# A change to a kernel

A Trainium2 kernel in raw Bass. Each change is traced through the code before it is run; then its result is given, and at the end why.

## The inputs

From the reference program:

~~~python
D_MODEL = 1024
BATCH = 1
SEQ = 1024
DEPTH = 1
D_HEAD = 64
N_HEADS_TOTAL = D_MODEL // D_HEAD
D_MIX = N_HEADS_TOTAL * D_HEAD
N_HEADS_DSA = N_HEADS_TOTAL // 2
N_HEADS_FOX = N_HEADS_TOTAL - N_HEADS_DSA
N_IDX_HEADS = 4
D_IDX = 64
TOP_K_MAX = 256
ROPE_THETA = 500000.0
ROT_DIM = D_HEAD // 4
ROT_DIM_IDX = D_IDX // 4
D_FF = ((8 * D_MODEL // 3 + 255) // 256) * 256
BLOCK_Q_FOX = 128
BLOCK_Q_DSA = 64
N_MOD = 6
RMS_EPS = 1e-6
SPLIT_SIZES = (
    N_HEADS_DSA * D_HEAD,
    N_HEADS_DSA * D_HEAD,
    N_HEADS_DSA * D_HEAD,
    N_IDX_HEADS * D_IDX,
    D_IDX,
    N_IDX_HEADS,
    N_HEADS_FOX * D_HEAD,
    N_HEADS_FOX * D_HEAD,
    N_HEADS_FOX * D_HEAD,
    N_HEADS_FOX,
)
D_IN = int(sum(SPLIT_SIZES))
SPLIT_POINTS = [int(v) for v in np.cumsum(SPLIT_SIZES)[:-1]]
kernel_name = "hymba_dsa_fox_adaln_block"
_drawn_inputs = setup_inputs
def setup_inputs(seed: int = 0) -> dict:
    key = jax.random.key(seed)
    ks = jax.random.split(key, 16)
    f32 = jnp.float32
    nrm = lambda k, shape, s: jax.random.normal(k, shape, f32) * s
    x = jax.random.normal(ks[0], (BATCH, SEQ, D_MODEL), f32)
    c = jax.random.normal(ks[1], (BATCH, D_MODEL), f32)
    offset = jax.random.randint(ks[2], (BATCH, 1), 0, 1024, dtype=jnp.int32)
    positions = (offset + jnp.arange(SEQ, dtype=jnp.int32)[None, :]).astype(jnp.int32)
    return {
        "x": x,
        "c": c,
        "positions": positions,
        "ada_w": nrm(ks[3], (DEPTH, D_MODEL, N_MOD * D_MODEL), 0.5 * D_MODEL ** -0.5),
        "ada_b": nrm(ks[4], (DEPTH, N_MOD * D_MODEL), 0.02),
        "norm_attn_g": 1.0 + nrm(ks[5], (DEPTH, D_MODEL), 0.02),
        "w_in": nrm(ks[6], (DEPTH, D_MODEL, D_IN), D_MODEL ** -0.5),
        "b_forget": 2.0 + nrm(ks[7], (DEPTH, N_HEADS_FOX), 0.5),
        "dsa_norm_g": 1.0 + nrm(ks[8], (DEPTH, N_HEADS_DSA * D_HEAD), 0.02),
        "fox_norm_g": 1.0 + nrm(ks[9], (DEPTH, N_HEADS_FOX * D_HEAD), 0.02),
        "w_out": nrm(ks[10], (DEPTH, D_MIX, D_MODEL), D_MIX ** -0.5),
        "norm_ffn_g": 1.0 + nrm(ks[11], (DEPTH, D_MODEL), 0.02),
        "w_gate": nrm(ks[12], (DEPTH, D_MODEL, D_FF), D_MODEL ** -0.5),
        "w_up": nrm(ks[13], (DEPTH, D_MODEL, D_FF), D_MODEL ** -0.5),
        "w_down": nrm(ks[14], (DEPTH, D_FF, D_MODEL), D_FF ** -0.5),
        "final_norm_g": 1.0 + nrm(ks[15], (D_MODEL,), 0.02),
    }
def setup_inputs(seed=0):
    import zlib
    import numpy as np
    out = dict(_drawn_inputs(seed))
    spreads = {}
    factors = {'norm_attn_g': 4.594,
     'dsa_norm_g': 8.0,
     'fox_norm_g': 8.0,
     'norm_ffn_g': 8.0,
     'final_norm_g': 2.867}
    for name, (base, spread) in spreads.items():
        noise = np.random.default_rng([zlib.crc32(name.encode()), seed]).standard_normal(out[name].shape)
        drawn = base * np.exp(spread * noise) if base else spread * noise
        out[name] = __import__('jax').numpy.asarray(drawn.astype(out[name].dtype))
    for name, factor in factors.items():
        out[name] = (out[name] * factor).astype(out[name].dtype)
    return out
~~~

## The kernel

This version passes the check below. Parts that the changes do not touch are left out, as marked.

~~~python
from contextlib import ExitStack
import numpy as np
import concourse.bass as bass
from concourse import mybir
F32 = mybir.dt.float32
F32R = mybir.dt.float32r
I32 = mybir.dt.int32
ALU = mybir.AluOpType
ACT = mybir.ActivationFunctionType
P = 128
SEQ = 1024
D = 1024
# ... lines 13 to 70 left out
                order.append(("tile", ch, t))
            order += between.get((ch, t), [])
    return order
PROJ_ORDER = proj_order()
RMAGIC = 1.5 * 2.0 ** 23
PI_IN = 3.1415925
INV_FREQ = np.float32(THETA) ** (-np.arange(0, ROT, 2, dtype=np.float32) / ROT)
TWO_PI_A = 6.28125
TWO_PI_B = float(np.float32(round((2 * np.pi - 6.28125) * 2 ** 20) / 2 ** 20))
TWO_PI_C = float(2 * np.pi - 6.28125 - round((2 * np.pi - 6.28125) * 2 ** 20) / 2 ** 20)
ROPE_STEPS = 19
CHOICE_TILES = ((), (1, 2, 6, 7), (1, 2, 6, 7))
CHOICE_LATE = {TT * hd + t: 1 for hd, tiles in enumerate(CHOICE_TILES) for t in tiles}
MOD_TILES = {hd: (6, 7) if hd < 6 else (1, 2, 6, 7) for hd in (*range(4, 12), 13)}
MOD_AT = [(hd, t) for hd, tiles in MOD_TILES.items() for t in tiles]
MOD_SLOT = [n % 2 if n < 4 else (n + 2) % 4 if n < 28 else 2 + n % 2 for n in range(4 * KT)]
MOD_PREV = [max((m for m in range(n) if MOD_SLOT[m] == MOD_SLOT[n]), default=None) for n in range(4 * KT)]
MOD_USES = [MOD_SLOT[:n + 1].count(MOD_SLOT[n]) for n in range(4 * KT)]
MOD_BASE = (0, 0, 2, 2)
V_PARTS = 4
V_HEADS = {5: 2, 9: 3}
WO_HEAD = [12, 12, 13, 13, 13, 14, 14, 14]
WO_LAST = (0, 1)
Y_GROUPS = [(k, half) for ks in (range(KT // 2, KT), range(KT // 2)) for half in range(2) for k in ks]
CHOICE_OPS = 8
CHOICE_EARLY = 5 * CHOICE_OPS
MOD_UNITS = [12 * TT + 4, 12 * TT + 5, 13 * TT + 4, 13 * TT + 5, 14 * TT + 3, 14 * TT + 4, 14 * TT + 5, 14 * TT + 6]
MOD_GROUP = (0, 1, 4, 5, 6, 7, 2, 3)
MOD_NEEDS = {0: 8, 1: 8, 2: 32, 3: 32, 4: 16, 5: 16, 6: 24, 7: 24}
TURNED = (1, 2, 4, 5)
VALUES = (3, 6)
QK_BASE = {1: 0, 2: 1, 4: 2, 5: 3}
ANGLE_UNITS = [TT + 5, TT + 6, 2 * TT + 5, 2 * TT + 6]
ROPE_HEADS = (4, 5, 6)
REPS = P // HALF
PAIRS = FT // 2
FORMS = ["2", "4", "3", "5", "1", "6", "7"]
N_FORM = len(FORMS)
LEFT = {"1": ((0, 0), (1, 1), 1), "2": ((1, 0), (1, 1), 1), "3": ((0, 0), None, 0), "4": ((1, 1), None, 0),
        "5": ((0, 0), (0, 1), 1), "6": ((1, 0), (0, 0), -1), "7": ((0, 1), (1, 1), -1)}
COPIES = {"2": 2, "4": 3, "3": 4, "5": 4, "1": 4, "6": 4, "7": 4}
COMBINED = {"2": 0, "4": 1, "3": 2, "5": 4, "1": 6, "6": 7, "7": 8}
def products():
    order = []
    for i in range(PAIRS):
        if i == 0:
            for first, last in ((0, 2), (2, 4), (4, 5), (5, 6), (6, N_FORM)):
                for mat in range(2):
                    order += [(i, mat, f) for f in FORMS[first:last]]
        else:
            for mat in range(2):
                order += [(i, mat, f) for f in FORMS]
    return order
SEQ_FF = products()
AT_FF = {key: m for m, key in enumerate(SEQ_FF)}
# ... lines 126 to 134 stand in the diff
DOWN_RAW_A = 6
DOWN_RAW_B = 6
GU_SUM = {"2": ("12", "22", 1), "7": ("21", "22", -1), "1": ("11", "22", 1), "5": ("11", "21", 1), "6": ("12", "11", -1)}
GU_ORDER = list(GU_SUM)
GU_ALONE = {"4": ("22", 3), "3": ("11", 4)}
RIGHT = {"1": ((0, 0), (1, 1), 1), "2": ((0, 0), None, 0), "3": ((0, 1), (1, 1), -1), "4": ((1, 0), (0, 0), -1),
         "5": ((1, 1), None, 0), "6": ((0, 0), (0, 1), 1), "7": ((1, 0), (1, 1), 1)}
DOWN_SUMS = [m for m in range(N_DOWN) if RIGHT[DOWN[m // PAIRS]][1]]
GA_BASE = 4 * [16] + 2 * [8 * (N_PROJ - PIECES)]
GB_BASE = 4 * [32] + 2 * [8 * KT]
GB_TARGET = []
for _m in range(N_DOWN):
    GB_TARGET.append((GB_TARGET[_m - DOWN_RAW_B] if _m >= DOWN_RAW_B else GB_BASE[_m]) + (32 if _m in DOWN_SUMS else 16))
GU_BASE = dict(zip(DOWN, 2 * [8 * (NC - 1) * TT] + [16 * MOD_SLOT.count(0), 16 * MOD_SLOT.count(1)] + 2 * [32 * V_PARTS] + [16]))
def done_first(t):
    return slice(BANK, D) if t < TT // 2 else slice(0, BANK)
def done_last(t):
    return slice(0, BANK) if t < TT // 2 else slice(BANK, D)
DOWN_BY_V = [m for m in DOWN_SUMS if m % PAIRS % 3 == 1]
SEM_USED = 1
COPIED_OUT = {0: (2, 2), 1: (9, 1), 3: (13, 1)}
LATE_DOWN = 4
def halves(n):
    return [(b, min(BANK, n - b)) for b in range(0, n, BANK)]
def transposes_plan():
    order = []
    for s in range(UNITS + 2):
        hd, t = divmod(s, TT)
        if s in ANGLE_UNITS:
            order.append(("C", ANGLE_UNITS.index(s)))
        if s in MOD_UNITS:
            order.append(("M", MOD_GROUP[MOD_UNITS.index(s)]))
        if s >= 2:
            order += [("T", s - 2, b) for b in range(len(halves(P * ((s - 2) % TT + 1))))]
    return order
def build(nc, x, c, positions, ada_w, ada_b, norm_attn_g, w_in, b_forget, dsa_norm_g, fox_norm_g,
          w_out, norm_ffn_g, w_gate, w_up, w_down, final_norm_g, out):
    x, c, positions, out = x[0], c[0], positions[0], out[0]
    ada_w, ada_b, w_in, w_out = ada_w[0], ada_b[0], w_in[0], w_out[0]
    w_gate, w_up, w_down = w_gate[0], w_up[0], w_down[0]
    qk_dram = nc.dram_tensor("qk_scratch", (len(TURNED), GW, SEQ), F32, kind="Internal").ap()
    v_dram = nc.dram_tensor("v_scratch", (len(VALUES), SEQ, GW), F32, kind="Internal").ap()
    cum_dram = nc.dram_tensor("cum_scratch", (2, NH, SEQ), F32, kind="Internal").ap()
    x1_dram = nc.dram_tensor("x1_scratch", (SEQ, D), F32, kind="Internal").ap()
    g2_dram = nc.dram_tensor("g2_scratch", (1, D), F32, kind="Internal").ap()
    gu_dram = nc.dram_tensor("gu_scratch", (len(DOWN), PAIRS, P, BANK), F32, kind="Internal").ap()
    plan = transposes_plan()
    group_no = {g: n for n, g in enumerate(plan)}
    with ExitStack() as ctx:
        def sem(name):
            return ctx.enter_context(nc.semaphore(name))
        def alloc(stack, name, shape, dt=F32):
            return stack.enter_context(nc.sbuf_tensor(name, shape, dt))
        def at(kb, name, shape, dt=F32):
            with ExitStack() as s:
                if kb:
# ... lines 191 to 276 left out
        WS = [at(kb, f"WS{i}", [P, 2, KT // 2, P], F32R) for i, kb in enumerate((104, 108, 112, 116, 16, 20, 24))]
        WSf = [at(kb + 2, f"WSf{i}", [P, KT // 2, P]) for i, kb in enumerate((104, 108, 112, 116, 16, 20, 24))]
# ... lines 279 to 295 left out
        def mod_weights(n):
            slot = MOD_SLOT[n]
            return (adar, adax)[slot // 2][:, slot % 2, :]
# ... lines 299 to 405 left out
        ws_sum = sem("ws_sum")
        ws_hi = sem("ws_hi")
        ws_ready = sem("ws_ready")
        ws_low_v = mod1_ok
        pr_pe = sem("pr_pe")
# ... lines 411 to 425 left out
        def low_done(engine, m):
            by_v = sum(e <= m for e in DOWN_BY_V)
# ... lines 428 to 450 left out
        def _(sp):
# ... lines 452 to 516 left out
            for ch in range(1, NC):
# ... lines 518 to 531 left out
                for t in range(TT):
# ... lines 533 to 537 left out
                    else:
                        dst = v_dram[VALUES.index(ch), t * P:(t + 1) * P, :]
# ... lines 540 to 568 left out
            for hd in range(2 * NH - 2):
# ... lines 570 to 589 left out
                    for i, dst in enumerate((g1b[0:1, :], mod23[0:1, 0, :], mod23[0:1, 1, :], g2b[0:1, :])):
                        sp.dma_start(dst, ada_b[(2 + i) * D:(3 + i) * D].rearrange("(a n) -> a n", a=1)
                                     ).then_inc(mod_bias_in, 16)
                part = 0
                while n_mod < sum(h <= hd + 1 for h, _ in MOD_AT):
                    load_mod(n_mod)
                    n_mod += 1
                    if hd in V_HEADS and part < V_PARTS:
                        load_values(V_HEADS[hd], part)
                        part += 1
            for k in range(4, KT):
                load_out(k)
            sp.wait_ge(pv_pe, UNITS)
            def load_ff(i, mat, n):
                col = (2 * i + n) * P
                src = (w_gate, w_up)[mat][:, col:col + P].rearrange("(k p) n -> p k n", p=P)
                sp.dma_start(rawf[mat][n][:], src).then_inc(rawf_in[mat][n], 16)
            load_ff(0, 0, 1)
            load_ff(0, 0, 0)
            sp.wait_ge(tp_ev, group_no[("M", 3)] + 1)
            sp.dma_start(g2_dram, g2b[0:1, :]).then_inc(g2_out, 16)
            for t in range(TT):
                if t % 4 == 0:
                    sp.wait_ge(yt_pe, 12 + t)
                sp.dma_start(O[:, t, :], x[t * P:(t + 1) * P, :]).then_inc(x_tile[t], 16)
            sp.wait_ge(g2_out, 16)
            load_ff(0, 1, 1)
            for t in range(TT):
                sp.wait_ge(x1_ok, 2 * t + 2)
                sp.dma_start(x1_dram[t * P:(t + 1) * P, :], O[:, t, :]).then_inc(x_tile[t], 16)
            sp.wait_ge(h2_pe, 2 * TT)
            load_ff(0, 1, 0)
            def load_down(m):
                form, j = DOWN[m // PAIRS], m % PAIRS
                if m >= DOWN_RAW_A:
                    sp.wait_ge(ga_lo, m - DOWN_RAW_A + 1)
                elif m == 0:
                    sp.wait_ge(x_lo, 3)
                elif m == 3:
                    sp.wait_ge(pr_pe, len(SEQ_FF))
                sp.wait_ge(gu_out[form], GU_BASE[form] + 16 * (j + 1))
                sp.dma_start(rawa[m % DOWN_RAW_A][:], gu_dram[int(form) - 1, j]).then_inc(ga_in[m % DOWN_RAW_A], 16)
                if m >= DOWN_RAW_B:
                    low_done(sp, m - DOWN_RAW_B)
                elif m in (0, 2):
                    sp.wait_ge(ws_ready, ws_count(AT_FF[PAIRS - 1, m // 2, FORMS[-1]]))
                for e, part in enumerate(RIGHT[form][0:2]):
                    if part:
                        row, col = (2 * j + part[0]) * P, part[1] * BANK
                        sp.dma_start(rawb[m % DOWN_RAW_B][:, e, :],
                                     w_down[row:row + P, col:col + BANK]).then_inc(gb_in[m % DOWN_RAW_B], 16)
            def store_sums(i):
                for e, f in enumerate(GU_ORDER):
                    sp.wait_ge(gs_ok, len(GU_ORDER) * i + e + 1)
                    sp.dma_start(gu_dram[int(f) - 1, i], GS[f][:]).then_inc(gu_out[f], 16)
            for i in range(PAIRS):
                for mat in range(2):
                    if i + 1 < PAIRS:
                        sp.wait_ge(ws_ready, ws_count(AT_FF[i, mat, FORMS[-1]]))
                        for n in (1, 0):
                            load_ff(i + 1, mat, n)
                    if mat == 0 and i >= 1:
                        store_sums(i - 1)
                if i == PAIRS - 1:
                    for m in range(DOWN_RAW_A):
                        load_down(m)
                for f, (q, e) in GU_ALONE.items():
                    sp.wait_ge(mul_ok, 4 * i + e)
                    sp.dma_start(gu_dram[int(f) - 1, i], Cu[q][:]).then_inc(gu_out[f], 16)
            for m in range(DOWN_RAW_A, N_DOWN):
                load_down(m)
                if m == 8:
                    store_sums(PAIRS - 1)
                step, rest = divmod(m - PAIRS, 2)
                if rest == 0 and 0 <= step < TT:
                    sp.wait_ge(x_tile[step], 48)
                    sp.dma_start(x1s[step // 4][:, step % 4, :], x1_dram[step * P:(step + 1) * P, :]).then_inc(x1_in, 16)
                if m == 2 * PAIRS + 6:
                    sp.dma_start(g2r[:], g2_dram.to_broadcast([P, D])).then_inc(g2_out, 16)
                if m == 4 * PAIRS:
                    sp.dma_start(fgr[:], final_norm_g.rearrange("(a n) -> a n", a=1).to_broadcast([P, D])).then_inc(fgain_in, 16)
            for t in range(TT - 1):
                sp.wait_ge(fin_ok, t + 1)
                sp.wait_ge(fin_half, SEM_USED + t + 1)
                sp.dma_start(out[t * P:(t + 1) * P, :], x1s[t // 4][:, t % 4, :]).then_inc(out_done, 16)
            sp.wait_ge(fin_half, SEM_USED + TT)
            sp.dma_start(out[(TT - 1) * P:TT * P, 0:BANK], x1s[1][:, TT // 2 - 1, 0:BANK]).then_inc(out_done, 16)
            sp.wait_ge(fin_ok, TT)
            sp.dma_start(out[(TT - 1) * P:TT * P, BANK:D], x1s[1][:, TT // 2 - 1, BANK:D]).then_inc(out_done, 16)
            sp.wait_ge(out_done, 16 * (TT + 1))
        @block.gpsimd
        def _(pool):
            pool.memset(ident[:], 0.0).then_inc(const_st, 1)
            pool.memset(ones[:], 1.0).then_inc(const_st, 1)
            pool.memset(causal[:], BIG).then_inc(const_st, 1)
            pool.memset(epsc[:], EPS).then_inc(const_st, 1)
            pool.memset(sel[:, 0:sel_off(FIRST_TOPK)], 0.0).then_inc(const_st, 1)
            pool.wait_ge(const_st, 5)
            pool.affine_select(out=ident[:], in_=ident[:], compare_op=ALU.not_equal, fill=1.0, base=0,
                               pattern=[[-1, P]], channel_multiplier=1).then_inc(const_ok, 1)
            pool.affine_select(out=tri[:], in_=ones[:], compare_op=ALU.is_ge, fill=0.0, base=0,
                               pattern=[[1, P]], channel_multiplier=-1).then_inc(const_ok, 1)
            pool.affine_select(out=causal[:], in_=causal[:], compare_op=ALU.is_gt, fill=0.0, base=0,
                               pattern=[[1, P]], channel_multiplier=-1).then_inc(const_ok, 1)
            pool.wait_ge(const_ok, 3)
            for t in range(FIRST_TOPK):
                o = sel_off(t) + t * P
                pool.tensor_copy(sel[:, o:o + P], causal[:]).then_inc(const_ok, 1)
            def split(n, hi, lo, src, inc=1, rounded=False):
                if not rounded:
                    pool.tensor_copy(hi, src).then_inc(w_hi, inc)
                pool.wait_ge(w_hi, n + 1)
                return pool.tensor_tensor(lo, src, hi.bitcast(F32), ALU.subtract)
            for n in range(N_PROJ):
                ch = n // PIECES
                w = IDXW if ch == 0 else GW
                if ch == 0:
# ... lines 707 to 725 left out
            def prepare(hd):
# ... lines 727 to 736 left out
                pool.tensor_tensor(low, Kd[b][rows, :], KA[i][rows, :].bitcast(F32), ALU.subtract).then_inc(k_lo, 1)
            def rotate(part):
# ... lines 739 to 746 left out
                    for i in range(2):
                        pool.tensor_tensor(RX[i][:], RX[i][:], cos[:], ALU.mult).then_inc(rope_d, 1)
                else:
                    pool.wait_ge(rope_d, 4)
                    pool.tensor_tensor(RX[0][:], RX[0][:], RT[1][:], ALU.subtract).then_inc(rope_d, 1)
                    pool.tensor_tensor(RX[1][:], RX[1][:], RT[0][:], ALU.add).then_inc(rope_d, 1)
            def split_out(k):
                pool.wait_ge(wo_in[k % 2], 16 * (k // 2 + 1))
                if k < 2:
                    pool.wait_ge(qk_pe, NH * TT)
                elif k in (2, 3):
                    pool.wait_ge(rope_out, ROPE_OUT)
                elif k == 4:
                    pool.wait_ge(pv_pe, 12 * TT)
                elif k == 5:
                    pool.wait_ge(md_done, 4 * KT)
                else:
                    pool.wait_ge(k_lo, 9 + k)
                    pool.wait_ge(q_lo, 9 + k)
                split(N_PROJ + k, wo[k][:, 0, :], wo[k][:, 1, :], adar[:, k % 2, :]).then_inc(w_ready, 1)
            pool.wait_ge(cumT_ok, 2)
            prepare(0)
            pool.wait_ge(pj_pe, NC * TT)
            prepare(1)
            for i, angle in enumerate((cosT, sinT)):
                pool.tensor_copy(spread[i][:], angle[:].unsqueeze(2).to_broadcast([P, TT, REPS, HALF])).then_inc(spread_ok, 1)
            for hd in range(2 * NH):
                if 1 <= hd and hd + 1 < 2 * NH:
                    prepare(hd + 1)
                    if hd == 1:
                        for dst in (g1b, g2b, mod23):
                            pool.memset(dst[:], 0.0).then_inc(md_ms, 1)
                    if hd + 1 in ROPE_HEADS:
                        rotate(ROPE_HEADS.index(hd + 1))
                for k in range(KT):
                    if WO_HEAD[k] == hd:
                        split_out(k)
            def left(i, mat, quadrant):
                n, kh = quadrant
                return rawf[mat][n][:, kh * KT // 2:(kh + 1) * KT // 2, :]
            def arrived(i, mat, form):
                a, b, sign = LEFT[form]
                for n in {a[0]} | ({b[0]} if b else set()):
                    pool.wait_ge(rawf_in[mat][n], 16 * (i + 2))
            def slot_sum(m):
                i, mat, form = SEQ_FF[m]
                a, b, sign = LEFT[form]
                arrived(i, mat, form)
                if m < 4:
                    pool.wait_ge(wo_part, 1 if m < 2 else 2)
                elif m < N_SLOT:
                    pool.wait_ge(x_tile[m], 48)
                    pool.wait_ge(h2_xn, m + 1)
                else:
                    pool.wait_ge(pr_pe, m - N_SLOT + 1)
# ... lines 802 to 808 stand in the diff
                hi, lo = WS[m % N_SLOT][:, 0], WS[m % N_SLOT][:, 1]
                if b is None:
                    arrived(i, mat, form)
                pool.wait_ge(ws_hi, m + 1)
                pool.tensor_tensor(lo, WSf[m % N_SLOT][:] if b else left(i, mat, a), hi.bitcast(F32),
                                   ALU.subtract).then_inc(ws_ready, 1)
            slot_sum(0)
            for m in range(len(SEQ_FF)):
                if m + 1 in SUMS:
                    slot_sum(m + 1)
                slot_low(m)
            def down_sum(m):
                r = rawb[m % DOWN_RAW_B]
                pool.wait_ge(gb_in[m % DOWN_RAW_B], GB_TARGET[m])
                pool.tensor_tensor(r[:, 0, :], r[:, 0, :], r[:, 1, :],
                                   ALU.add if RIGHT[DOWN[m // PAIRS]][2] > 0 else ALU.subtract).then_inc(gb_sum, 1)
            def down_part(m):
                b = BS[m % DOWN_SLOTS]
                pool.wait_ge(gb_in[m % DOWN_RAW_B], GB_TARGET[m])
                pool.wait_ge(gb_hi, m + 1)
                pool.tensor_tensor(b[:, 1, :], rawb[m % DOWN_RAW_B][:, 0, :], b[:, 0, :].bitcast(F32),
                                   ALU.subtract).then_inc(gb_lo, 1)
            if 0 in DOWN_SUMS:
                down_sum(0)
            for m in range(N_DOWN):
                if m + 1 in DOWN_SUMS:
                    down_sum(m + 1)
                if m not in DOWN_BY_V:
                    down_part(m)
            pool.wait_ge(fin_sq, TT)
            pool.wait_ge(fgain_in, 16)
            for t in range(TT):
                cols = done_first(t)
                v = x1s[t // 4][:, t % 4, cols]
                pool.tensor_tensor(v, v, fgr[:, cols], ALU.mult).then_inc(fin_gain, 1)
        @block.scalar
        def _(act):
            act.wait_ge(vec_ok, 1)
            act.activation(cact[:], ccol, ACT.Silu).then_inc(cact_ok, 1)
            def angles():
                act.wait_ge(rope_st, ROPE_STEPS)
                act.activation(sinT[:].rearrange("p t j -> p (t j)"), rp[:, 2, :], ACT.Sin).then_inc(rope_sin, 1)
                act.activation(cosT[:].rearrange("p t j -> p (t j)"), rp[:, 3, :], ACT.Sin).then_inc(rope_sin, 1)
            def first_norm(half):
                tiles = range(half * TT // 2, (half + 1) * TT // 2)
                for t in tiles:
                    act.wait_ge(x_tile[t], 16)
                    if t >= 1:
                        act.wait_ge(ssq_ok, t)
                    act.activation(squares[:], xs[:, t, :], ACT.Square, accum_out=stat[:, 0, t:t + 1]).then_inc(ssq_ok, 1)
                act.wait_ge(ssq_ok, tiles.stop)
                cols = slice(tiles.start, tiles.stop)
                act.activation(stat[:, 1, cols], stat[:, 0, cols], ACT.Sqrt, bias=epsc[:], scale=1.0 / D).then_inc(root_ok, 1)
            def first_turned(half, first, stop):
                for k in range(first, stop):
# ... lines 864 to 995 left out
            for s in range(UNITS + 2):
                hd, t = divmod(s, TT)
                if s in ANGLE_UNITS:
                    evac_group(("C", ANGLE_UNITS.index(s)))
                if s in MOD_UNITS:
                    evac_group(("M", MOD_GROUP[MOD_UNITS.index(s)]))
# ... lines 1002 to 1037 left out
            def slot_high(m):
                i, mat, form = SEQ_FF[m]
                a, b, sign = LEFT[form]
                if b:
                    act.wait_ge(ws_sum, SUMS.index(m) + 1)
                else:
                    act.wait_ge(rawf_in[mat][a[0]], 16 * (i + 2))
                    if m < 4:
                        act.wait_ge(wo_part, 1 if m < 2 else 2)
                    elif m < N_SLOT:
                        act.wait_ge(x_tile[m], 48)
                        act.wait_ge(h2_xn, m + 1)
                    else:
                        act.wait_ge(pr_pe, m - N_SLOT + 1)
                src = WSf[m % N_SLOT][:] if b else rawf[mat][a[0]][:, a[1] * KT // 2:(a[1] + 1) * KT // 2, :]
                act.copy(WS[m % N_SLOT][:, 0], src).then_inc(ws_hi, 1)
# ... lines 1054 to 1062 left out
            for m in range(4, N_SLOT):
                slot_high(m)
            def copies(m):
                i, mat, form = SEQ_FF[m]
                C = (Cg, Cu)[mat]
                src = PS[:, m % N_SLOT, :]
                done = copied[mat]
# ... lines 1070 to 1072 left out
                if mat == 0:
# ... lines 1074 to 1096 left out
            def down_high(m):
# ... lines 1098 to 1109 left out
                if m in DOWN_SUMS:
                    act.wait_ge(gb_sum, DOWN_SUMS.index(m) + 1)
# ... lines 1112 to 1119 left out
            for m, (i, mat, form) in enumerate(SEQ_FF):
                copies(m)
                if mat == 0 and form == "1":
                    silu(i, "21", 1)
                    silu(i, "12", 3)
                if mat == 0 and form == "7":
                    silu(i, "22", 7)
                    silu(i, "11", 8)
                if m in X_HIGH_AT:
                    e = X_HIGH_AT.index(m)
                    act.wait_ge(x_sum, (3, 4, 6)[e])
                    act.copy(XH[e][:], XLf[e][:]).then_inc(x_hi, 1)
                if m + N_SLOT < len(SEQ_FF):
                    slot_high(m + N_SLOT)
# ... lines 1134 to 1174 left out
        def _(dve):
# ... lines 1176 to 1179 left out
            def first_lo(half):
                cols = slice(half * BANK, (half + 1) * BANK)
                for k in range(KT):
# ... lines 1183 to 1189 left out
                    dve.tensor_tensor(hl[:, k, cols], hf1[:, g % 4, :], hh[:, k, cols].bitcast(F32),
                                      ALU.subtract).then_inc(nt_lo, 1)
# ... lines 1192 to 1252 left out
            dve.tensor_tensor(x1, tm[0], tm[1], ALU.subtract).then_inc(ir_st, 1)
# ... lines 1254 to 1257 left out
            def index_item(m):
# ... lines 1259 to 1267 left out
                dve.tensor_tensor(ixs[:, m % 2, :, 1, :], q, ixs[:, m % 2, :, 0, :], ALU.subtract).then_inc(ix_ready, 1)
            index_item(0)
            index_item(1)
            for half in range(2):
                cols = slice(half * BANK, (half + 1) * BANK)
                dve.wait_ge(ix_ev, half + 1)
                dve.tensor_tensor(kbi[:, cols], PS[:, 4 + half, :], kai[:, cols].bitcast(F32), ALU.subtract).then_inc(ix_kb, 1)
# ... lines 1275 to 1284 left out
            def score(t):
# ... lines 1286 to 1301 left out
                dve.tensor_tensor(sel[:, o + n - P:o + n], sel[:, o + n - P:o + n], causal[:],
                                  ALU.subtract).then_inc(sc_mask, 1)
# ... lines 1304 to 1422 left out
            def query_lo(hd):
                q = QT[0 if hd == 0 else 2 - hd % 2]
                dve.wait_ge(qk_hi, 2 * hd + 2)
                dve.tensor_tensor(q[DH:P, :], Qd[hd % 2][DH:P, :], q[DH:P, :].bitcast(F32), ALU.subtract).then_inc(q_lo, 1)
# ... lines 1427 to 1433 left out
            dve.tensor_tensor(fg[:, 3, :], fg[:, 2, :], fg[:, 1, :], ALU.subtract).then_inc(fg_v, 1)
# ... lines 1435 to 1440 left out
            dve.tensor_tensor(cumT[:, 1, :], PS[0:NH * TT, 5, 0:P], cumT[:, 0, :].bitcast(F32),
                              ALU.subtract).then_inc(cumT_ok, 1)
# ... lines 1443 to 1502 left out
            for s in range(UNITS):
# ... lines 1504 to 1519 left out
                if (hd, t) in MOD_AT:
                    modulation(MOD_AT.index((hd, t)))
                advance(CHOICE_LATE.get(s, 0))
            def y_low(g):
# ... lines 1524 to 1526 left out
                dve.scalar_tensor_tensor(out=yl[:, k, cols], in0=PS[:, 4 + g % 4, :], scalar=gains[:, 1, k:k + 1],
                                         in1=yh[:, k, cols].bitcast(F32), op0=ALU.mult, op1=ALU.subtract).then_inc(yt_lo, 1)
# ... lines 1529 to 1554 left out
            def halves_of(t):
# ... lines 1556 to 1565 left out
                if half == 0:
                    dve.tensor_tensor(both[mixed], lower, upper, ALU.subtract).then_inc(h2_st, 1)
                else:
                    dve.tensor_tensor(both[mixed], upper, lower, ALU.subtract).then_inc(h2_st, 1)
                dve.wait_ge(h2_st, n_st[0] + 1)
                dve.tensor_tensor(lo[plain], alone, hi[plain].bitcast(F32), ALU.subtract).then_inc(h2_lo, 1)
# ... lines 1572 to 1575 left out
                dve.tensor_tensor(lo[mixed], both[mixed], hi[mixed].bitcast(F32), ALU.subtract).then_inc(h2_lo, 1)
# ... lines 1577 to 1602 left out
                        dve.wait_ge(h2_pe, 2 * (t - 1))
                    dve.tensor_scalar(xn2[:, t % 2, :], O[:, t, :], rstd[:, 2, t:t + 1], None, ALU.mult).then_inc(h2_xn, 1)
                if s >= 1:
                    halves_of(s - 1)
                if s == TT - 1:
                    x_both(1, 0)
            def x_low(e):
                dve.wait_ge(x_hi, e + 1)
                dve.tensor_tensor(XL[e][:], XLf[e][:], XH[e][:].bitcast(F32), ALU.subtract).then_inc(x_lo, 1)
            def combine(m):
                i, mat, form = SEQ_FF[m]
                C = (Cg, Cu)[mat]
                src = PS[:, m % N_SLOT, :]
                acted, done = copied[mat], combined[mat]
                if form == "2":
                    return
                dve.wait_ge(pr_pe, m + 1)
                if form == "4":
                    dve.wait_ge(acted, 4 * i + 3)
                    dve.tensor_tensor(C["21"][:], src, C["21"][:], ALU.add).then_inc(done, 1)
                elif form == "3":
                    dve.wait_ge(acted, 4 * i + 4)
                    dve.tensor_tensor(C["22"][:], src, C["22"][:], ALU.add).then_inc(done, 1)
                elif form == "5":
                    dve.wait_ge(acted, 4 * i + 4)
                    dve.tensor_tensor(C["12"][:], src, C["12"][:], ALU.add).then_inc(done, 1)
                    dve.tensor_tensor(C["11"][:], C["11"][:], src, ALU.subtract).then_inc(done, 1)
                elif form == "1":
                    dve.wait_ge(done, 8 * i + 4)
                    dve.tensor_tensor(C["22"][:], src, C["22"][:], ALU.add).then_inc(done, 1)
                    dve.tensor_tensor(C["11"][:], src, C["11"][:], ALU.add).then_inc(done, 1)
                elif form == "6":
                    dve.wait_ge(done, 8 * i + 5)
                    dve.tensor_tensor(C["22"][:], src, C["22"][:], ALU.add).then_inc(done, 1)
                else:
                    dve.wait_ge(done, 8 * i + 6)
                    dve.tensor_tensor(C["11"][:], src, C["11"][:], ALU.add).then_inc(done, 1)
            def gate_times_up(i, q, e, ready):
                dve.wait_ge(silu_ok, 4 * i + e)
                dve.wait_ge(combined[1], 8 * i + ready)
                dve.tensor_tensor(Cu[q][:], Cu[q][:], Cg[q][:], ALU.mult).then_inc(mul_ok, 1)
            def gu_sum(i, e):
                f = GU_ORDER[e]
                a, b, sign = GU_SUM[f]
                dve.wait_ge(mul_ok, 4 * i + (3 if e < 2 else 4))
                if i >= 1:
                    dve.wait_ge(gu_out[f], GU_BASE[f] + 16 * i)
                dve.tensor_tensor(GS[f][:], Cu[a][:], Cu[b][:], ALU.add if sign > 0 else ALU.subtract).then_inc(gs_ok, 1)
            def down_low(m):
                dve.wait_ge(ga_in[m % DOWN_RAW_A], GA_BASE[m % DOWN_RAW_A] + 16 * (m // DOWN_RAW_A + 1))
                dve.wait_ge(ga_hi, m + 1)
                dve.tensor_tensor(AS[m % DOWN_SLOTS][:, 1, :], rawa[m % DOWN_RAW_A][:],
                                  AS[m % DOWN_SLOTS][:, 0, :].bitcast(F32), ALU.subtract).then_inc(ga_lo, 1)
                if m in DOWN_BY_V:
                    b = BS[m % DOWN_SLOTS]
# ... lines 1658 to 1663 stand in the diff
                combine(m)
                if mat == 0 and i >= 1 and form in ("2", "4", "3"):
                    gu_sum(i - 1, 2 + ("2", "4", "3").index(form))
                if mat == 1 and form == "1":
                    gate_times_up(i, "21", 1, 1)
                if mat == 1 and form == "6":
                    gate_times_up(i, "12", 2, 3)
                if mat == 1 and form == "7":
                    gate_times_up(i, "22", 3, 7)
                    gate_times_up(i, "11", 4, 8)
                    if i < PAIRS - 1:
                        gu_sum(i, 0)
# ... lines 1676 to 1690 stand in the diff
            def chained(ins):
                ins.then_inc(dn_mul, 1)
                n_chain[0] += 1
                dve.wait_ge(dn_mul, n_chain[0])
            def down_add(q, p, tt, op):
                ps, c = PS[:, 4 * (p % 2) + tt, :], CD[q][:, tt, :]
                if op == ALU.add:
                    return dve.tensor_tensor(c, ps, c, ALU.add)
                return dve.tensor_tensor(c, c, ps, ALU.subtract)
            def down_result(q, p, tt, held=True):
                half, col = int(q[0]) - 1, int(q[1]) - 1
                cols = slice(col * BANK, (col + 1) * BANK)
                ps = PS[:, 4 * (p % 2) + tt, :]
                if held:
                    chained(dve.tensor_tensor(ps, ps, CD[q][:, tt, :], ALU.add))
                chained(dve.tensor_tensor(ps, ps, g2r[:, cols], ALU.mult))
                return dve.tensor_tensor(x1s[half][:, tt, cols], ps, x1s[half][:, tt, cols], ALU.add)
            def down_evac(p, tt):
                if p == 2 and tt == 0:
                    dve.wait_ge(x1_in, 16 * TT)
                    dve.wait_ge(g2_out, 32)
                dve.wait_ge(dn_pe, TT // 2 * p + tt + 1)
                if p in COPIED_OUT:
                    first, step = COPIED_OUT[p]
                    dve.wait_ge(cd_ok, first + step * tt)
                form = DOWN[p]
                if form == "1":
                    last = down_add("11", p, tt, ALU.add)
                elif form == "3":
                    chained(down_add("22", p, tt, ALU.add))
                    last = down_result("12", p, tt)
                elif form == "2":
                    chained(down_add("22", p, tt, ALU.subtract))
                    return
                elif form == "4":
                    chained(down_add("11", p, tt, ALU.add))
                    last = down_result("21", p, tt)
                elif form == "7":
                    last = down_result("11", p, tt)
                else:
                    last = down_result("22", p, tt, held=False)
                last.then_inc(dn_ev, 1)
            def partial_result(p, tt):
                ps = PS[:, 4 * (p % 2) + tt, :]
                chained(dve.tensor_tensor(ps, CD["22"][:, tt, :], g2r[:, BANK:D], ALU.mult))
                dve.tensor_tensor(x1s[1][:, tt, BANK:D], ps, x1s[1][:, tt, BANK:D], ALU.add).then_inc(dn_ev, 1)
            def finish(t):
                dve.wait_ge(fin_root, t + 1)
                dve.reciprocal(rstd[:, 3, t:t + 1], stat[:, 1, t:t + 1]).then_inc(fin_rstd, 1)
                dve.wait_ge(fin_rstd, t + 1)
                cols = done_last(t)
                v = x1s[t // 4][:, t % 4, cols]
                dve.scalar_tensor_tensor(out=v, in0=v, scalar=rstd[:, 3, t:t + 1], in1=fgr[:, cols], op0=ALU.mult,
                                         op1=ALU.mult).then_inc(fin_ok, 1)
            for m in range(2, N_DOWN + 2 * TT):
# ... lines 1746 to 1773 left out
        def _(pe):
# ... lines 1775 to 1960 left out
            for s in range(UNITS + 3):
# ... lines 1962 to 1964 left out
                if s in ANGLE_UNITS:
                    turn(("C", ANGLE_UNITS.index(s)))
                if s in MOD_UNITS:
                    turn(("M", MOD_GROUP[MOD_UNITS.index(s)]))
# ... lines 1969 to 2015 left out
            for t in range(TT):
                pe.wait_ge(yt_lo, 2 * KT - (4 if t < 4 else 0))
                if t == TT - 1:
                    for q in (2 * t, 2 * t + 1):
                        pe.wait_ge(x1_ok, q - 3)
                        out_part(q, WO_LAST, True, False)
                for nh in range(2):
                    q = 2 * t + nh
                    if q < 4:
                        done = out_part(q, dsa_rows, False, True)
                    elif t == TT - 1:
                        done = out_part(q, range(len(WO_LAST), KT), False, True)
                    else:
                        pe.wait_ge(x1_ok, q - 3)
                        done = out_part(q, range(KT), True, True)
                    done.then_inc(op_pe, 1)
                if t >= 1:
                    turn2(t - 1)
            def right(form):
                first, second = slice(0, BANK), slice(BANK, SEQ)
                upper, lower = slice(0, KT // 2), slice(KT // 2, KT)
                if form in ("2", "4", "3", "5"):
                    cols = first if form in ("2", "4") else second
                    rows = upper if form in ("2", "3") else lower
                    return yh[:, rows, cols], yl[:, rows, cols]
                e = ("1", "6", "7").index(form)
                return XH[e], XL[e]
            def product(m, cols):
                w = WS[m % N_SLOT]
                xh, xl = right(SEQ_FF[m][2])
                for k in range(KT // 2):
                    last = three(PS[:, m % N_SLOT, cols], (w[:, 0, k, :], w[:, 1, k, :]), (xh[:, k, cols], xl[:, k, cols]),
                                 k == 0, k == KT // 2 - 1)
                return last
            for m, (i, mat, form) in enumerate(SEQ_FF):
                if m == 2:
                    turn2(TT - 1)
                if m == 0:
                    pe.wait_ge(h2_lo, TT)
                if m < 4:
                    pe.wait_ge(x1_ok, 2 * TT - 3 + m)
                if m == 6:
                    pe.wait_ge(h2_act, 2 * TT)
                if i == 0 and form in ("1", "6", "7"):
                    pe.wait_ge(x_lo, ("1", "6", "7").index(form) + 1)
                if m >= N_SLOT:
                    i0, mat0, form0 = SEQ_FF[m - N_SLOT]
                    pe.wait_ge(copied[mat0], 4 * i0 + COPIES[form0])
                    pe.wait_ge(combined[mat0], 8 * i0 + COMBINED[form0])
                if m == 4:
                    pe.wait_ge(h2_lo, 2 * (TT - 1))
                    for e in (4, 5):
                        pe.wait_ge(ws_ready, e + 1)
                        product(e, slice(0, BANK - P))
                    pe.wait_ge(h2_lo, 2 * TT)
# ... lines 2071 to 2078 stand in the diff
            def down(m, tt, first, stop):
                a, b = AS[m % DOWN_SLOTS], BS[m % DOWN_SLOTS]
                rows = slice(tt * P, (tt + 1) * P)
                return three(PS[:, 4 * (m // PAIRS % 2) + tt, :], (a[:, 0, rows], a[:, 1, rows]), (b[:, 0, :], b[:, 1, :]),
                             first, stop)
            def bank_free(p, tt):
                if p < 2:
                    for e in range(len(SEQ_FF) - N_SLOT, len(SEQ_FF)):
                        if e % N_SLOT == 4 * p + tt:
                            i0, mat0, form0 = SEQ_FF[e]
                            pe.wait_ge(copied[mat0], 4 * i0 + COPIES[form0])
                            pe.wait_ge(combined[mat0], 8 * i0 + COMBINED[form0])
                elif p == 2:
                    pe.wait_ge(cd_ok, 2 * tt + 2)
                else:
                    pe.wait_ge(dn_ev, TT // 2 * (p - 3) + tt + 1)
            for p in range(len(DOWN)):
                late = LATE_DOWN if p == len(DOWN) - 1 else 1
                for j in range(PAIRS - late):
                    m = p * PAIRS + j
                    pe.wait_ge(ga_lo, m + 1)
                    low_done(pe, m)
                    for tt in range(TT // 2):
                        if j == 0:
                            bank_free(p, tt)
                        last = down(m, tt, j == 0, False)
                    last.then_inc(dj_pe, 1)
                pe.wait_ge(ga_lo, (p + 1) * PAIRS)
                low_done(pe, (p + 1) * PAIRS - 1)
                for tt in range(TT // 2):
                    for j in range(PAIRS - late, PAIRS):
                        last = down(p * PAIRS + j, tt, False, j == PAIRS - 1)
                    last.then_inc(dn_pe, 1)
_INS = ['x', 'c', 'positions', 'ada_w', 'ada_b', 'norm_attn_g', 'w_in', 'b_forget', 'dsa_norm_g', 'fox_norm_g', 'w_out',
        'norm_ffn_g', 'w_gate', 'w_up', 'w_down', 'final_norm_g']
def kernel(**inputs):
    import numpy as _np
    import concourse.bacc as _bacc
    from concourse import mybir as _mybir
    from concourse.bass_utils import run_bass_kernel_spmd as _run
    nc = _bacc.Bacc("TRN2", target_bir_lowering=False, num_devices=1)
    arrays, args = {}, []
    for name in _INS:
        a = _np.ascontiguousarray(inputs[name])
        arrays[f"in_{name}_dram"] = a
        args.append(nc.dram_tensor(f"in_{name}_dram", a.shape, _mybir.dt.from_np(a.dtype), kind="ExternalInput").ap())
    args.append(nc.dram_tensor("out_dram", (1, SEQ, D), _mybir.dt.float32, kind="ExternalOutput").ap())
    build(nc, *args)
    r = _run(nc, [arrays], core_ids=[0])
    return r.results[0]["out_dram"]
~~~

## The check

Each version is built for the chip and then run in the instruction-level simulator with its race detector on. The run must end, and the outputs must be finite and agree with the reference within bounds. A version can fail by a data race, a semaphore race, a deadlock, NaN or inf, wrong values, a read of memory that it has not written, or a refusal by the build. The simulator fills memory that was never written with NaN and refuses most reads of bytes that still belong to an earlier tile.

## Change 1, to the kernel above

~~~diff
--- before.py
+++ after.py
@@ -126,9 +126,9 @@
 SUMS = [m for m, key in enumerate(SEQ_FF) if LEFT[key[2]][1]]
 N_SLOT = 7
 X_HIGH_AT = (1, 2, 5)
-LOW_BY_V = 8
+LOW_BY_V = (8, 9, 10, 11, 12, 13)
 def ws_count(m):
-    return m + 1 - (m >= LOW_BY_V)
+    return m + 1 - sum(m >= e for e in LOW_BY_V)
 DOWN = ["5", "1", "3", "2", "4", "7", "6"]
 N_DOWN = len(DOWN) * PAIRS
 DOWN_SLOTS = 6
@@ -802,7 +802,7 @@
                 pool.tensor_tensor(WSf[m % N_SLOT][:], left(i, mat, a), left(i, mat, b),
                                    ALU.add if sign > 0 else ALU.subtract).then_inc(ws_sum, 1)
             def slot_low(m):
-                if m == LOW_BY_V:
+                if m in LOW_BY_V:
                     return
                 i, mat, form = SEQ_FF[m]
                 a, b, sign = LEFT[form]
@@ -1658,6 +1658,11 @@
                     dve.wait_ge(gb_hi, m + 1)
                     dve.tensor_tensor(b[:, 1, :], rawb[m % DOWN_RAW_B][:, 0, :], b[:, 0, :].bitcast(F32),
                                       ALU.subtract).then_inc(gb_lo_v, 1)
+            def weight_low(m):
+                slot = m % N_SLOT
+                dve.wait_ge(ws_hi, m + 1)
+                dve.tensor_tensor(WS[slot][:, 1], WSf[slot][:], WS[slot][:, 0].bitcast(F32),
+                                  ALU.subtract).then_inc(ws_low_v, 1)
             x_both(0, 1)
             x_both(1, 1)
             for m, (i, mat, form) in enumerate(SEQ_FF):
@@ -1676,15 +1681,20 @@
                         gu_sum(i, 1)
                 if m == 1:
                     x_low(0)
-                    dve.wait_ge(ws_hi, LOW_BY_V + 1)
-                    dve.tensor_tensor(WS[LOW_BY_V % N_SLOT][:, 1], WSf[LOW_BY_V % N_SLOT][:],
-                                      WS[LOW_BY_V % N_SLOT][:, 0].bitcast(F32), ALU.subtract).then_inc(ws_low_v, 1)
+                    weight_low(8)
                 if m == 3:
+                    weight_low(9)
                     x_low(1)
                     x_both(2, 0)
+                    weight_low(10)
                     x_both(2, 1)
                 if m == 5:
+                    weight_low(11)
                     x_low(2)
+                if m == 6:
+                    weight_low(12)
+                if m == 7:
+                    weight_low(13)
                 if m - len(SEQ_FF) in (-8, -6):
                     down_low((m - len(SEQ_FF) + 8) // 2)
             n_chain = [0]
@@ -2071,8 +2081,8 @@
                 if m in (4, 5):
                     product(m, slice(BANK - P, BANK)).then_inc(pr_pe, 1)
                     continue
-                if m == LOW_BY_V:
-                    pe.wait_ge(ws_low_v, 3)
+                if m in LOW_BY_V:
+                    pe.wait_ge(ws_low_v, 3 + LOW_BY_V.index(m))
                 else:
                     pe.wait_ge(ws_ready, ws_count(m))
                 product(m, slice(0, BANK)).then_inc(pr_pe, 1)
~~~

### Trace

1. The diff by hunk.
 - Hunk 1: `LOW_BY_V` becomes six indices, 8 to 13, and `ws_count(m)` subtracts how many of them are at or below m.
 - Hunk 2: `slot_low` in the pool queue returns early for those six, so six former `ws_ready` increments there shrink to none (8 was already skipped).
 - Hunk 3: the vector helper `weight_low(m)` waits `ws_hi`, reads `WSf` and `WS[:,0]`, writes `WS[:,1]` and increments `ws_low_v`.
 - Hunk 4: the vector queue calls it for 8 at m=1, 9 and 10 at m=3, 11 at m=5, 12 at m=6 and 13 at m=7.
 - Hunk 5: the PE waits `ws_low_v` at 3 + index, that is 3 to 8.

2. Product numbering. For i=0, `products()` gives m0, m1 = mat 0 forms 2, 4; m2, m3 = mat 1 forms 2, 4; m4, m5 = mat 0 forms 3, 5; m6, m7 = mat 1 forms 3, 5; m8, m9 = form 1 for mats 0, 1; m10, m11 = form 6; m12, m13 = form 7. For i=1, m14 to m20 are mat 0 and m21 to m27 are mat 1. Forms 1, 6 and 7 all have a second quadrant in `LEFT`, so 8 to 13 are all in `SUMS` and `WSf` really holds their sum, as `weight_low` assumes.

3. Is `weight_low` a legal operation with ordered operands? `WSf` sits at kb + 2 KiB with 2048 bytes per partition, which is the second half of the 4096-byte `WS` slot. The output therefore lies exactly on input `WSf`, elementwise, as it did in the pool version. The sum is written by `slot_sum`, which increments `ws_sum`; `slot_high` waits `ws_sum` and then increments `ws_hi`; the vector queue waits `ws_hi` at m+1. That chain orders both inputs.

4. Is the PE count right? `ws_low_v` is `mod1_ok`, and the previous code awaited 3 for the single increment, which puts its base at 2. The vector queue raises it in the order 8, 9, 10, 11, 12, 13, giving 3, 4, 5, 6, 7, 8. `3 + LOW_BY_V.index(m)` matches: m=8 awaits 3, m=13 awaits 8. The other increments of `mod1_ok` are in left-out lines.

5. Can the vector queue block everyone?
 - For 9, `slot_high(9)` follows `copies(2)` on the scalar queue and `slot_sum(9)` needs `pr_pe` 3; the vector queue at m=3 has already seen 4.
 - For 10, `slot_high(10)` follows `copies(3)` and `slot_sum(10)` needs `pr_pe` 4, also seen. The scalar queue's `x_sum` waits by then are 3 and 4, and the wait for 6 is at its m=5, after `x_both(2, 1)` has been issued at vector m=3.
 - For 11, `pr_pe` 5 is needed when 6 has been seen. For 12, 6 is needed with 7 seen, and the scalar queue's m=5 wait `x_sum` 6 is served from vector m=3. For 13, 7 is needed with 8 seen.
 - PE products up to 7 await only pool lows. No cycle appears in the printed lines.

6. Slot reuse. `slot_sum(15)` rewrites slot 1 after `pr_pe` 9, which is product 8, which itself waited for the low of 8. `slot_sum(20)` waits `pr_pe` 14 and so follows product 13. These writes stay ordered.

7. Who else uses `ws_count`? The SP loop does: `sp.wait_ge(ws_ready, ws_count(AT_FF[i, mat, FORMS[-1]]))`, followed by `load_ff(i + 1, mat, n)`, which overwrites `rawf[mat][n]`. Before, at i=0 mat 0, the index was 12 and the threshold 13 - 1 = 12, met only after `slot_low(12)`, hence after every mat 0 sum. Now it is 13 - 5 = 8. For mat 1 the index is 13 and the threshold 14 - 6 = 8.

8. When does `ws_ready` reach 8? It is raised by lows 0 to 7 alone. The pool loop runs `slot_sum(m + 1)` and then `slot_low(m)`, so at the eighth increment only `slot_sum(8)` has been issued among the six. Still to come are `slot_sum(9)`, (10), (11), (12) and (13).

9. What do those sums read? `slot_sum(10)` is mat 0 form 6, quadrants (1,0) and (0,0): `rawf[0][1]` and `rawf[0][0]`. `slot_sum(12)` is form 7, quadrants (0,1) and (1,1): both tensors again. `slot_sum(9)`, (11) and (13) read `rawf[1][0]` and `rawf[1][1]`. The SP queue, once past 8, issues `load_ff(1, 0, 1)` and `load_ff(1, 0, 0)`, then with the same threshold `load_ff(1, 1, 1)` and `load_ff(1, 1, 0)`.

10. Does another wait hold the DMA or the sums? On the SP queue, the last wait before this loop is `h2_pe` at 2 * TT, concerning the activations' transposes, not products 3 to 6. The `store_sums` call is skipped at i=0. On the pool side, `arrived(0, mat, form)` waits `rawf_in` at 32, a value already reached by the i=0 load and still met at 48, so it neither precedes nor follows the new load. `slot_sum(10)` also waits `pr_pe` 4, which delays the read and does nothing to the DMA. The Trainium skill's page "DMA: Bandwidth & Descriptors" says DMA engines do not wait on semaphores; any wait happens on the issuing sequencer. Nothing orders these reads before the write.

11. Do later pairs suffer as well? For i=1 mat 0, `ws_count(20)` = 21 - 6 = 15: lows 0 to 7 plus 14 to 20, exactly 15. For mat 1, 28 - 6 = 22 covers low 27. These thresholds stay correct, because their own last form is still finished on the pool queue. The hole is confined to the first pair.

12. Weighing. The vector arithmetic, the PE counts and the slot reuse hold. The fault is the lost guard on `rawf`: the SP queue is released at 8 instead of 12 and 13, and the loads of pair 1 overwrite raw weights that sums 9 to 13 of pair 0 have yet to read. The missing order exists on every schedule. Wrong finite values could follow from early overwriting, but the race detector should meet the unordered DMA write against the pool read first. The forecast is a data race on `rawf`.

Verdict before the run: it fails with a data race (chance of passing: 3 in 100).

### Result

The version failed with a data race.

~~~text
RaceCondition: Single-core race (core 0)
WRITE(rawg1) without proper synchronization with prior op READ(rawg1) which is Pool instruction #169, but this WRITE is only synchronized with Pool instructions through #167. The current op is SDMA packets on HWDGE queue of SP (qSPDynamicHW) engines 0,1,2,3,4,5,6,7,8,9,10,11,12,13,14,15 (#270 on engine 0).
Prior Instruction I-1603 :  PL TensorTensor wait:S[pr_pe]>=4 out=[dt.float32@WSf3_set:[[512, 128], [1, 512]]] in=[dt.float32@rawg1_set:[[1024, 128], [1, 512]], dt.float32@rawg0_set:[[1024, 128], [1, 512]]] op=AluOpType.subtract  update:S[ws_sum]++1
Current Instruction I-496 :  SP DMACopy wait:S[ws_ready]>=8 out=[dt.float32@rawg1_set:[[1024, 128], [128, 8], [1, 128]]] in=[dt.float32@in_w_gate_dram_set+384:[[2816, 128], [360448, 8], [1, 128]]] queue=qSPDynamicHW mode=Copy oob_is_err=True cce_op=AluOpType.bypass single_packet=False ant_dge_precooked=True  update:S[block_in1]+=16
~~~

## Trying a fix

Steps 7 to 9 already found this fault. The message's `ws_ready` >= 8 is the SP guard of `load_ff(1, 0, 1)`, writing `rawg1`; `pr_pe` >= 4 with `WSf3` identifies `slot_sum(10)`, the unfinished Pool read. The repair must cover each matrix's last sum, besides its remaining pool lows.

~~~diff
--- before.py
+++ after.py
@@ -647,4 +647,5 @@
                     if i + 1 < PAIRS:
                         sp.wait_ge(ws_ready, ws_count(AT_FF[i, mat, FORMS[-1]]))
+                        sp.wait_ge(ws_sum, SUMS.index(AT_FF[i, mat, FORMS[-1]]) + 1)
                         for n in (1, 0):
                             load_ff(i + 1, mat, n)
~~~

In pair 0 the SP queue now waits for `ws_sum` 9 and 10, the completions of sums 12 and 13. `ws_ready` 8 still covers the single-quadrant readers and, through `ws_hi`, their scalar copies. Sums 12 and 13 need `pr_pe` 6 and 7 and already loaded weights, so no new cycle appears. Later pairs gain only a wait already implied. The remaining risk is a second fault in the moved lows or a left-out use of `mod1_ok`. Chance of passing: 88 in 100.

The patched version passed the check.

The pass confirms that waiting for sums 12 and 13 before pair 1's loads removes the reported race, and the moved lows showed no deadlock or wrong value; the patched version was not run on a chip. The patch cures the fault, and all six vector lows stay. It gives up only the unsafe early reload. From pair 1 on the added wait repeats order that `ws_ready` already gives. The other `ws_count` waits on the SP queue, in `load_down`, concern the last pair and need no mending.

## Why change 1 failed

A DMA may overwrite a buffer that a compute engine other than its issuer reads only after its issuing queue has waited, there or earlier, for something that follows each of those reads. The Trainium skill's page "DMA: Bandwidth & Descriptors" puts such waits on the issuing sequencer. Before the change, lows 12 and 13 followed the sums on the Pool queue and supplied that order. A chip would be exposed too, though corruption there is not shown by a run.

The trace in hindsight. The forecasts before both runs were right. Steps 7 to 10 decided the first one. Step 1 is false in "six former `ws_ready` increments": the pool made five of them, 9 to 13. Step 5 is false in "PE products up to 7 await only pool lows": product 4 also waits `h2_lo`, and product 7 waits `copied` at 2. Step 6 is false in "`slot_sum(15)` rewrites slot 1": 15 is form 4, with no sum; `slot_high(15)` rewrites it after `pr_pe` 9. Step 4 inferred the base of `mod1_ok` from the former wait for 3; the increments that make up that base are in left-out lines. The patched version keeps the vector lows and passes, which settles in simulation the doubts about counts and deadlock.

To carry over. When work moves to another queue and a shared count is lowered to match, list every wait on that count, and check which other reads and writes of the old queue the wait also covered, such as sums of raw buffers before a reload.
